# A change to a kernel

A Trainium2 kernel in raw Bass. Each change is traced through the code before it is run; then its result is given, and at the end why.

## The inputs

From the reference program:

~~~python
D_MODEL = 1024
BATCH = 1
SEQ = 512
DEPTH = 1
N_Q_HEADS = 16
N_KV_HEADS = 4
HEAD_DIM = 64
WINDOW = 128
ATTN_BLOCK = WINDOW
SSD_EXPAND = 2
D_INNER = SSD_EXPAND * D_MODEL
SSD_HEAD_DIM = 64
N_SSD_HEADS = D_INNER // SSD_HEAD_DIM
N_SSD_GROUPS = 4
D_STATE = 128
SSD_CONV = 4
CHUNK = 128
D_FF = 2816
FFN_CONV = 3
EPS = 1e-5
NEG = -1e30
Q_DIM = N_Q_HEADS * HEAD_DIM
KV_DIM = N_KV_HEADS * HEAD_DIM
BC_DIM = N_SSD_GROUPS * D_STATE
XBC_DIM = D_INNER + 2 * BC_DIM
IN_SPLITS = (Q_DIM, KV_DIM, KV_DIM, D_INNER, XBC_DIM, N_SSD_HEADS, D_MODEL, D_MODEL)
IN_DIM = sum(IN_SPLITS)
kernel_name = "hybrid_swa_sink_ssd_convffn"
_drawn_inputs = setup_inputs
def setup_inputs(seed: int = 0) -> dict:
    key = jax.random.key(seed)
    ks = jax.random.split(key, 24)
    f32 = jnp.float32
    nrm = lambda k, shape, scale: jax.random.normal(k, shape, f32) * scale
    dt0 = jnp.exp(jax.random.uniform(ks[9], (DEPTH, N_SSD_HEADS), f32,
                                     jnp.log(0.001), jnp.log(0.1)))
    return {
        "x": nrm(ks[0], (BATCH, SEQ, D_MODEL), 1.0),
        "norm1_w": 1.0 + nrm(ks[1], (DEPTH, D_MODEL), 0.02),
        "w_in": nrm(ks[2], (DEPTH, D_MODEL, IN_DIM), D_MODEL ** -0.5),
        "b_gate": nrm(ks[3], (DEPTH, 2 * D_MODEL), 0.02),
        "attn_sinks": nrm(ks[4], (DEPTH, N_Q_HEADS), 0.5),
        "w_attn_o": nrm(ks[5], (DEPTH, Q_DIM, D_MODEL), Q_DIM ** -0.5),
        "ssd_conv_w": nrm(ks[6], (DEPTH, SSD_CONV, XBC_DIM), SSD_CONV ** -0.5),
        "ssd_conv_b": nrm(ks[7], (DEPTH, XBC_DIM), 0.02),
        "dt_bias": dt0 + jnp.log(-jnp.expm1(-dt0)),
        "a_log": jnp.log(jax.random.uniform(ks[10], (DEPTH, N_SSD_HEADS), f32, 1.0, 16.0)),
        "d_skip": 1.0 + nrm(ks[11], (DEPTH, N_SSD_HEADS), 0.02),
        "ssd_norm_w": 1.0 + nrm(ks[12], (DEPTH, D_INNER), 0.02),
        "w_ssd_o": nrm(ks[13], (DEPTH, D_INNER, D_MODEL), D_INNER ** -0.5),
        "w_out": nrm(ks[14], (DEPTH, D_MODEL, D_MODEL), D_MODEL ** -0.5),
        "norm2_w": 1.0 + nrm(ks[15], (DEPTH, D_MODEL), 0.02),
        "w_up": nrm(ks[16], (DEPTH, D_MODEL, 2 * D_FF), D_MODEL ** -0.5),
        "ffn_conv_w": nrm(ks[17], (DEPTH, FFN_CONV, 2 * D_FF), FFN_CONV ** -0.5),
        "ffn_conv_b": nrm(ks[18], (DEPTH, 2 * D_FF), 0.02),
        "w_down": nrm(ks[19], (DEPTH, D_FF, D_MODEL), D_FF ** -0.5),
        "final_norm_w": 1.0 + nrm(ks[20], (D_MODEL,), 0.02),
    }
def setup_inputs(seed=0):
    import zlib
    import numpy as np
    out = dict(_drawn_inputs(seed))
    spreads = {}
    factors = {'norm1_w': 3.161,
     'b_gate': 8.0,
     'attn_sinks': 28.496,
     'ssd_conv_b': 3.838,
     'd_skip': 62.704,
     'ssd_norm_w': 5.556,
     'norm2_w': 4.27,
     'ffn_conv_b': 4.311,
     'final_norm_w': 8.709}
    for name, (base, spread) in spreads.items():
        noise = np.random.default_rng([zlib.crc32(name.encode()), seed]).standard_normal(out[name].shape)
        drawn = base * np.exp(spread * noise) if base else spread * noise
        out[name] = __import__('jax').numpy.asarray(drawn.astype(out[name].dtype))
    for name, factor in factors.items():
        out[name] = (out[name] * factor).astype(out[name].dtype)
    return out
~~~

## The kernel

This version passes the check below. Parts that the changes do not touch are left out, as marked.

~~~python
import concourse.bass as bass
from concourse import mybir
from contextlib import ExitStack
F32 = mybir.dt.float32
F32R = mybir.dt.float32r
I32 = mybir.dt.int32
ALU = mybir.AluOpType
ACT = mybir.ActivationFunctionType
AX = mybir.AxisListType
P = 128
SEQ, D = 512, 1024
NT = SEQ // P
KT = D // P
HQ, HKV, HD = 16, 4, 64
GQ = HQ // HKV
DI = 2 * D
NH, NG, NS = 32, 4, 128
HG = NH // NG
TG = DI // NG // P
XBC = DI + 2 * NG * NS
FF = 2816
FT = FF // P
EPS = 1e-5
NEG = -1e30
# ... lines 25 to 33 left out
CH = 2048
VW = HKV * HD + NH
CHUNKS = [("vd", 0), ("vd", 1), ("k", 0)] + [("q", i) for i in range(4)]
# ... lines 37 to 43 left out
SO_BANK = (0, 2, 4, 0)
# ... lines 45 to 47 left out
AT = {ch: n for n, ch in enumerate(CHUNKS)}
UP0 = AT[("up", 0)]
UP_LOOP = (1, FT // 2 - 1)
def is_loop(kind, i):
    return kind == "up" and UP_LOOP[0] <= i // 2 < UP_LOOP[1]
def opens_loop(kind, i):
    return kind == "up" and i == 2 * UP_LOOP[0]
FORM_B = ("vd", "out", "down")
DONE = {}
_n = 0
# ... lines 58 to 66 left out
N_ATT = NT * HKV
N_SSD = NG * NT
SLOTS = {"PE": 2, "ACT": 3, "DVE": 3, "POOL": 1}
ATT_STAGES = (
    ("PE", "scores", 1), ("PE", "probs_t", 5), ("PE", "values", 7), ("ACT", "own_scores", 1),
    ("ACT", "exponentials", 4), ("ACT", "probs_t_out", 7), ("ACT", "attended_hi", 10),
    ("DVE", "mask_and_max", 1), ("DVE", "probabilities", 4), ("DVE", "probs_t_own", 7),
    ("DVE", "attended_lo", 10), ("POOL", "probs_t_prev", 2))
SSD_STAGES = (
    ("PE", "x_and_bc", 1), ("PE", "products", 4), ("PE", "sum_features", 7), ("ACT", "load_decay", -7),
    ("ACT", "end_decay", -4), ("ACT", "load_start_decay", 4), ("ACT", "bc_out", 1), ("ACT", "start_decay", 5),
    ("ACT", "squares", 7), ("ACT", "decay", 2), ("DVE", "end_decay", -4), ("DVE", "x_dt", 2),
    ("DVE", "decayed_cb", 3), ("DVE", "new_state", 5), ("DVE", "gated_y", 5), ("POOL", "x_skip_term", 1),
    ("POOL", "sum_tiles", 1), ("POOL", "mask_decay", -2))
RIDES = {}
def ride(engine, slot, what, n):
    RIDES.setdefault((engine, slot), []).append((n, what))
def first_unit(n):
    if n < N_SSD // 2:
        return 2 * AT[("ga", 0)] + 2.125 * n
    return 2 * AT[("xs", 6)] - 1 + 1.875 * (n - N_SSD // 2)
for _n in range(N_ATT):
    for _e, _w, _v in ATT_STAGES:
        ride(_e, int((2 * AT[("bc", 0)] - 4.5 + 1.5 * _n) * SLOTS[_e]) + _v, _w, _n)
for _n in range(N_SSD):
    for _e, _w, _v in SSD_STAGES:
        ride(_e, int(first_unit(_n) * SLOTS[_e]) + _v, _w, _n)
for _g in range(NG):
    _n = _g * NT + NT - 1
    _u = int(first_unit(_n)) + 4
    ride("PE", 2 * _u + 3, "spread_rms", _n)
    for _k in range(TG + 1):
        for _e in ("ACT", "DVE"):
            ride(_e, 3 * (_u + (_k if _g < NG - 1 else min(_k, 1))) + 2, "group_norm", (_g, _k))
_u = 2 * AT[("q", 1)] + 1
ride("PE", 2 * _u + 1, "cumulated_decay", -2)
ride("PE", 2 * _u + 5, "cumulated_decay", -1)
ride("ACT", 3 * _u + 2, "cumulated_decay", -2)
ride("DVE", 3 * _u + 8, "cumulated_decay", -1)
def rides_at(engine, c, u, slot=0):
    return sorted(RIDES.get((engine, SLOTS[engine] * (2 * c + u) + slot), []),
                  key=lambda r: r[0] if isinstance(r[0], int) else r[0][0] * NT + NT - 1.5)
def att_step(n):
    return 2 * (n // 8) + n % 2, (n % 8) // 2
def hybrid_layer(nc, x, norm1_w, w_in, b_gate, attn_sinks, w_attn_o, ssd_conv_w, ssd_conv_b, dt_bias,
# ... lines 112 to 114 left out
    with ctx:
        base = 16512
        def sb(name, shape, kb, dt=F32):
            return nc.alloc_sbuf_tensor_at(name, shape, dt, offset=base + int(kb * 1024))
# ... lines 119 to 143 left out
        S = sb("scores", [P, 2, GQ, P], 128)
# ... lines 145 to 148 left out
        ag_of = [sb(f"decay{i}", [P, 3, HG, P], o) for i, o in enumerate((128, 160))]
        xc_of = [sb(f"xdt{i}", [P, SEQ], o) for i, o in enumerate((140, 172))]
        xcd_of = [sb(f"xdt_decayed{i}", [P, SEQ], o) for i, o in enumerate((142, 174))]
        e2 = sb("decay_off", [P, TG, P], 176)
        st = sb("state", [P, SEQ], 178)
        yo = sb("y_off", [P, SEQ], 180)
        bncb = sb("b_nat_cb", [P, 2 * P], 182)
        gdiag = sb("group_rstd_diagonals", [P, NT, P], 203.5)
        sq1 = sb("y_sq_pair", [P, 2 * P], 205.5)
        sq2 = sb("y_sq_sum", [P, P], 206.5)
        mix_hi = sb("mix_hi", [P, KT, SEQ], 144, F32R)
        mix_lo = sb("mix_lo", [P, KT, SEQ], 160, F32R)
        h = sb("h", [P, NT, D], 0)
# ... lines 162 to 172 left out
        ident = sb("ident", [P, P], 192)
        ones = sb("ones", [P, P], 192.5)
        tri = sb("tri", [P, P], 193)
        ntri = sb("neg_tri", [P, P], 193.5)
        mprevT = sb("mask_prev_t", [P, P], 194)
        mprev = sb("mask_prev", [P, P], 194.5, I32)
        negt = sb("neg_tile", [P, P], 195)
        pcol = sb("param_cols", [P, 3, P], 195.5)
        small = sb("small", [P, 512], 197)
        dt = sb("dt", [P, NT, NH], 199)
        nacs = sb("neg_acs", [P, NT, NH], 199.5)
        ddt = sb("dt_decay", [P, 2, HG], 200)
        cdec = sb("chunk_decay", [P, 2, HG], 200.125)
# ... lines 186 to 192 left out
        PS = ctx.enter_context(nc.psum_tensor("banks", [P, 8, 512], F32))
        NX = XBC // P
        PARAM_SIZES = (5 * NX, 4 * FT + 32, 4 * FT)
        CW = lambda k, t: cwh[:, k * NX + t:k * NX + t + 1]
        CB = lambda t: cwh[:, 4 * NX + t:4 * NX + t + 1]
        bg0 = 4 * FT
        snw = pcol[:, 1, bg0 + 16:bg0 + 32]
        def FW(k, j, f):
            if j:
                return fwh[:, k, bass.ds(f, 1)]
            return pcol[:, 1 + k // 2, bass.ds((k % 2) * 2 * FT + f, 1)]
# ... lines 204 to 207 left out
        epsc = small[:, 68:69]
        dd8 = small[:, 72:80]
        fss, fsd, frs = small[:, 80:84], small[:, 84:88], small[:, 88:92]
        gsd, grs = small[:, 172:176], small[:, 176:180]
        fhs, fhb = small[:, 160:164], small[:, 164:168]
        hss, hsd, hrs = small[:, 92:96], small[:, 96:100], small[:, 100:104]
        acs_d = nc.dram_tensor("acs_scratch", [NH, SEQ], F32, kind="Internal").ap()
        mixa_d = nc.dram_tensor("mixa_scratch", [KT, P, SEQ], F32, kind="Internal").ap()
        gs_d = nc.dram_tensor("gs_scratch", [KT, P, SEQ], F32, kind="Internal").ap()
        PARAM_ROWS = [
# ... lines 218 to 229 left out
        def sem(name):
            return ctx.enter_context(nc.semaphore(name))
# ... lines 232 to 236 left out
        consts = sem("consts")
# ... lines 238 to 245 left out
        acs_mm, acs_ev, acs_out, acs_tp, acs_nat = [sem("acs_" + s) for s in ("mm", "copied", "stored", "t", "nat")]
# ... lines 247 to 255 left out
            "transposed", "pt", "ptc", "ptp", "pv", "hi", "lo")]
        d_ab = [sem(f"ssd_acs_in{i}") for i in range(3)]
        d_e2 = sem("ssd_acs2_in")
        (d_x, d_bc, d_bcs, d_seg, d_exp, d_m, d_e2x, d_dd, d_de, d_cd, d_ddt, d_xc, d_xcd, d_dxs, d_stm,
         d_mm, d_yo, d_yd, d_yx, d_y, d_sq, d_s1, d_s2, d_sum, d_stp) = [sem("ssd_" + s) for s in (
             "xs_t", "b_cb", "b_cb_copied", "seg", "exp", "m", "e2", "dd", "dexp", "cdec", "ddt", "xc", "xcd",
             "x_skip", "st_scaled", "diag", "yoff", "yadd", "yskip", "y", "sq", "sq1", "sq2", "sum", "state")]
        g_dg, g_bc = sem("gnorm_diagonals"), sem("gnorm_broadcast")
        g_sd, g_rs, g_w, g_hi, g_lo = [sem("gnorm_" + s) for s in ("root", "rstd", "weighted", "hi", "lo")]
        so_in = [sem(f"so_in{j}") for j in range(2)]
        so_g, so_a, so_hi, so_lo = [sem("so_" + s) for s in ("gated", "added", "hi", "lo")]
# ... lines 267 to 274 left out
        def down_tiles(i):
            sizes = (3, 3, 4, 4, 4, 4)
            kc = i % 6
            return sum(sizes[:kc]), sizes[kc]
# ... lines 279 to 281 left out
            def cols(w, k0, nk, c0, nc_):
                return w[k0 * P:(k0 + nk) * P, c0:c0 + nc_].rearrange("(t p) n -> p t n", p=P)
# ... lines 284 to 321 left out
        def tiles_in(c):
            kind, i = CHUNKS[c]
            if kind == "vd":
                return 4, VW
            if kind == "down":
                return down_tiles(i)[1], 512
            return (4, 512) if kind == "out" else (KT, 256)
        def halves(c):
            n, w = tiles_in(c)
            return (0, (n // 2) * w), ((n // 2) * w, n * w)
# ... lines 332 to 337 left out
        def first_pair(it):
            return isinstance(it, int) and it == 0
        def tile_of(buf, f):
            return buf[:, f, :] if isinstance(f, int) else buf[:, bass.ds(f, 1), :].rearrange("p one l -> p (one l)")
        block = ctx.enter_context(nc.Block())
        @block.sync
        def _(eng):
            def load_up(it, j):
                c = UP0 + j
                slot = raw[:, c % 2, :].rearrange("p (t n) -> p t n", t=KT)
                eng.wait_ge(w_split, 4 * it + 2 * (c - 1))
                src = w_up[0][:, bass.ds(256 * it + j * FF, 256)].rearrange("(t p) n -> p t n", p=P)
                eng.dma_start(slot, src).then_inc(w_in_slot[c % 2], 16)
            for c in range(len(CHUNKS)):
                if opens_loop(*CHUNKS[c]):
                    with eng.Fori(*UP_LOOP) as it:
                        for j in range(2):
                            load_up(it, j)
                if is_loop(*CHUNKS[c]):
                    continue
                for t in ((0, 1), (2, 3))[c] if c < 2 else ():
                    eng.dma_start(xnat[:, t, :], x[0, t * P:(t + 1) * P, :]).then_inc(x_in[t], 16)
                    if t == 0:
                        eng.dma_start(n1row[:, :], norm1_w[0].unsqueeze(0).broadcast_to([P, D])).then_inc(n1_in, 16)
                if c >= 2:
                    eng.wait_ge(w_split, 2 * (c - 1))
                for dst, src in chunk_dmas(c):
                    eng.dma_start(dst, src).then_inc(w_in_slot[c % 2], 16)
                if c == 1:
                    for dst, src in PARAM_ROWS:
                        eng.dma_start(dst, src).then_inc(params_in, 16)
                if c == AT[("so", (2, 1))]:
                    eng.wait_ge(gemm_done, DONE[AT[("gs", 3)]])
                    eng.dma_start(h[:, :, :], x[0].rearrange("(t p) n -> p t n", p=P)).then_inc(h_in, 16)
                if c == AT[("out", 3)]:
                    eng.wait_ge(gemm_done, DONE[AT[("so", (3, 1))]])
                    eng.dma_start(n2row[:, :], norm2_w[0].unsqueeze(0).broadcast_to([P, D])).then_inc(n2_in, 16)
                if c == AT[("down", 3)]:
                    eng.wait_ge(gemm_done, DONE[AT[("up", 21)]])
                    eng.dma_start(fnw[:, :], final_norm_w.unsqueeze(0).broadcast_to([P, D])).then_inc(fnw_in, 16)
            for t in range(NT):
                for nh in range(2) if t == NT - 1 else (slice(0, 2),):
                    eng.wait_ge(f_out, 2 * t + (1 if nh == 0 else 2))
                    cols = slice(0, D) if t < NT - 1 else slice(nh * 512, nh * 512 + 512)
                    eng.dma_start(out[0, t * P:(t + 1) * P, cols], fo[:, t, cols]).then_inc(f_st, 16)
            eng.wait_ge(f_st, 16 * (NT + 1))
        @block.gpsimd
        def _(eng):
            n = [0]
            def made(ins):
                n[0] += 1
                ins.then_inc(consts, 1)
            made(eng.memset(epsc, EPS))
            for t_, val in ((ident, 0.0), (ones, 1.0), (tri, 1.0), (ntri, 0.0), (mprevT, 1.0), (negt, NEG)):
                made(eng.memset(t_[:, :], val))
            made(eng.memset(f32(mprev[:, :]), 1.0))
            eng.wait_ge(consts, 8)
            made(eng.affine_select(out=ident[:, :], in_=ident[:, :], compare_op=ALU.not_equal, fill=1.0, base=0,
                                   pattern=[[-1, P]], channel_multiplier=1))
            made(eng.affine_select(out=tri[:, :], in_=tri[:, :], compare_op=ALU.is_ge, fill=0.0, base=0,
                                   pattern=[[1, P]], channel_multiplier=-1))
            made(eng.affine_select(out=ntri[:, :], in_=ntri[:, :], compare_op=ALU.is_ge, fill=NEG, base=0,
                                   pattern=[[1, P]], channel_multiplier=-1))
            made(eng.affine_select(out=mprevT[:, :], in_=mprevT[:, :], compare_op=ALU.is_gt, fill=0.0, base=0,
                                   pattern=[[-1, P]], channel_multiplier=1))
# ... lines 403 to 411 left out
            for c, (kind, i) in enumerate(CHUNKS):
# ... lines 413 to 424 left out
                for u in range(2):
# ... lines 426 to 431 left out
                    for n, what in rides_at("POOL", c, u):
# ... lines 433 to 436 left out
                            eng.tensor_tensor(ptp_of[n % 2][:, :, :], pt[:, :, :],
                                              mprevT[:, :].unsqueeze(1).broadcast_to([P, GQ, P]),
                                              ALU.mult).then_inc(a_ptp, 1)
                        elif what == "mask_decay":
                            g, cc = n // NT, n % NT
                            ag = ag_of[n // 8][:, n % 3, :, :]
                            eng.wait_ge(d_cd, n + 1)
                            eng.wait_ge(d_dd, n + 1)
                            eng.tensor_tensor(ag, ag, ntri[:, :].unsqueeze(1).broadcast_to([P, HG, P]),
                                              ALU.add).then_inc(d_seg, 1)
                        elif what == "x_skip_term":
                            g, cc = n // NT, n % NT
                            eng.wait_ge(d_x, n + 1)
                            eng.wait_ge(pcols, 11)
                            v_ = xs[:, TG * g:TG * g + TG, cc * P:(cc + 1) * P]
                            eng.tensor_tensor(v_, v_, dsk[:, TG * g:TG * g + TG].unsqueeze(2)
                                              .broadcast_to([P, TG, P]), ALU.mult).then_inc(d_dxs, 1)
                        elif what == "sum_tiles":
                            eng.wait_ge(d_sq, n + 1)
                            if n:
                                eng.wait_ge(d_s2, n)
                            eng.tensor_tensor(sq1[:, :], yo[:, 0:2 * P], yo[:, 2 * P:4 * P], ALU.add).then_inc(d_s1, 1)
                            eng.wait_ge(d_s1, n + 1)
                            if n:
                                eng.wait_ge(d_sum, n)
                            eng.tensor_tensor(sq2[:, :], sq1[:, 0:P], sq1[:, P:2 * P], ALU.add).then_inc(d_s2, 1)
        @block.scalar
        def _(eng):
            A = nc.scalar
            def split(c, pairs=0):
                eng.wait_ge(w_in_slot[c % 2], 16 * pairs + loads_before[c])
                if c >= 2:
                    eng.wait_ge(gemm_done, 4 * pairs + DONE[c - 2])
                for lo_, hi_ in halves(c):
                    A.activation(whi[:, c % 2, lo_:hi_], raw[:, c % 2, lo_:hi_], ACT.Copy).then_inc(w_rounded, 1)
            def norm_square(t, k, src, scratch, total, root):
                if k:
                    eng.wait_ge(n_sq, k)
                A.activation(scratch, src[:, t, :], ACT.Square, accum_out=total[:, t:t + 1]).then_inc(n_sq, 1)
                eng.wait_ge(n_sq, k + 1)
                A.activation(root[:, t:t + 1], total[:, t:t + 1], ACT.Sqrt, bias=epsc, scale=1.0 / D).then_inc(n_sd, 1)
            def norm_round(t, k, hi):
                for hf in range(2):
                    eng.wait_ge(n_tp, 2 * k + hf + 1)
                    A.activation(hi[:, hf * KT // 2:(hf + 1) * KT // 2, t * P:(t + 1) * P],
                                 PS[:, 4 + 2 * (t % 2) + hf, :].rearrange("p (k l) -> p k l", l=P),
                                 ACT.Copy).then_inc(n_hi, 1)
            def rides(c, u, slot):
                for n, what in rides_at("ACT", c, u, slot):
# ... lines 486 to 518 left out
                    elif what == "load_decay":
# ... lines 520 to 528 left out
                        eng.dma_start(ag_of[n // 8][:, n % 3, :, :],
                                      rows_.unsqueeze(0).broadcast_to([P, HG, P])).then_inc(d_ab[n % 3], 16)
                    elif what == "end_decay":
                        a_ = ag_of[n // 8][:, n % 3, :, :]
                        eng.wait_ge(d_ab[n % 3], 16 * (n // 3 + 1))
                        if n >= 2:
                            eng.wait_ge(d_y, n - 1)
                        A.activation(cdec[:, n % 2, :], a_[:, :, P - 1], ACT.Exp).then_inc(d_cd, 1)
                        eng.wait_ge(d_dd, n + 1)
                        A.activation(dd8, dd8, ACT.Exp).then_inc(d_de, 1)
                    elif what == "decay":
                        a_ = ag_of[n // 8][:, n % 3, :, :]
                        eng.wait_ge(d_seg, n + 1)
                        for hd in range(HG):
                            col = HG * (n // NT) + hd
                            ins = A.activation(a_[:, hd, :], a_[:, hd, :], ACT.Exp, bias=nacs[:, n % NT, col:col + 1])
                        ins.then_inc(d_exp, 1)
                    elif what == "load_start_decay":
                        g, cc = n // NT, n % NT
                        if n:
                            eng.wait_ge(d_y, n)
                        for hh in range(2):
                            src = acs_d[HG * g:HG * g + HG, cc * P:(cc + 1) * P].rearrange("(i two) l -> two i l", two=2)[hh]
                            eng.dma_start(e2[hh * HD:(hh + 1) * HD, :, :],
                                          src.unsqueeze(0).broadcast_to([HD, TG, P])).then_inc(d_e2, 16)
                    elif what == "bc_out":
                        eng.wait_ge(d_bc, n + 1)
                        if n:
                            eng.wait_ge(d_m, n)
                            eng.wait_ge(d_mm, n)
                        A.activation(bncb[:, :], PS[:, 3, 0:2 * P], ACT.Copy).then_inc(d_bcs, 1)
                    elif what == "start_decay":
                        eng.wait_ge(d_e2, 32 * (n + 1))
                        A.activation(e2[:, :, :], e2[:, :, :], ACT.Exp).then_inc(d_e2x, 1)
                    elif what == "squares":
                        g, cc = n // NT, n % NT
                        eng.wait_ge(d_y, n + 1)
                        A.activation(yo[:, :].rearrange("p (i l) -> p i l", i=TG),
                                     sz[:, TG * g:TG * g + TG, cc * P:(cc + 1) * P], ACT.Square).then_inc(d_sq, 1)
                    elif what == "group_norm":
                        gg, part = n
                        f = TG * gg + part - 1
                        if part == 0:
                            eng.wait_ge(d_sum, NT * (gg + 1))
                            if gg:
                                eng.wait_ge(g_w, TG * gg)
                            A.activation(gsd, PS[:, 3, 2 * P:2 * P + NT], ACT.Sqrt, bias=epsc, scale=1.0 / (TG * P)).then_inc(g_sd, 1)
                        else:
                            eng.wait_ge(g_w, f + 1)
                            A.activation(y_hi[:, f, :], sz[:, f, :], ACT.Copy).then_inc(g_hi, 1)
            def up_unit(it, j, u):
# ... lines 580 to 582 left out
                if not first_pair(it):
                    eng.wait_ge(u_lo if j else u_mul, 2 * it + (u - 1))
                A.activation(dst, PS[:, b, :], ACT.Identity, bias=FW(3, j, 2 * it + u),
                             scale=FW(2, j, 2 * it + u)).then_inc(u_acc, 1)
                if j:
                    eng.wait_ge(u_tap, 8 * it + 2 * (2 * j + u) + 2)
# ... lines 589 to 699 left out
        def _(eng):
            V = nc.vector
            def bcast(cols, n, width):
                return cols.unsqueeze(2).broadcast_to([P, n, width])
            def split(c, pairs=0):
                if c == 2:
                    eng.wait_ge(w_split, 4)
                for k, (lo_, hi_) in enumerate(halves(c)):
                    eng.wait_ge(w_rounded, 4 * pairs + (2 * c + k + 1))
                    V.tensor_tensor(wlo[:, c % 2, lo_:hi_], raw[:, c % 2, lo_:hi_], f32(whi[:, c % 2, lo_:hi_]),
                                    ALU.subtract).then_inc(w_split, 1)
            def norm_scale(t, k, src, root, inv, dst, row):
                eng.wait_ge(n_sd, k + 1)
                V.reciprocal(inv[:, t:t + 1], root[:, t:t + 1]).then_inc(n_rs, 1)
                eng.wait_ge(n_rs, k + 1)
                if t == 0:
                    eng.wait_ge(n2_in if k else n1_in, 16)
                if k >= 2:
                    eng.wait_ge(n_tp, 2 * (k - 1))
                V.scalar_tensor_tensor(out=dst[:, t % 2, :], in0=src[:, t, :], scalar=inv[:, t:t + 1], in1=row[:, :],
                                       op0=ALU.mult, op1=ALU.mult).then_inc(n_sc, 1)
            def norm_lo(t, k, hi, lo):
                for hf in range(2):
                    eng.wait_ge(n_hi, 2 * k + hf + 1)
                    part = (slice(0, P), slice(hf * KT // 2, (hf + 1) * KT // 2), slice(t * P, (t + 1) * P))
                    V.tensor_tensor(lo[part], PS[:, 4 + 2 * (t % 2) + hf, :].rearrange("p (k l) -> p k l", l=P),
                                    f32(hi[part]), ALU.subtract).then_inc(n_lo, 1)
            def final_tile(t):
                if t == 0:
                    eng.wait_ge(fnw_in, 16)
                eng.wait_ge(f_sd, t + 1)
                V.reciprocal(frs[:, t:t + 1], fsd[:, t:t + 1]).then_inc(f_rs, 1)
                eng.wait_ge(f_rs, t + 1)
                for nh in range(2):
                    half_ = slice(nh * 512, nh * 512 + 512)
                    V.scalar_tensor_tensor(out=fo[:, t, half_], in0=h[:, t, half_], scalar=frs[:, t:t + 1],
                                           in1=fnw[:, half_], op0=ALU.mult, op1=ALU.mult).then_inc(f_out, 1)
            n_yo = n_yx = n_stm = 0
            def rides(c, u, slot):
                nonlocal n_yo, n_yx, n_stm
                for n, what in rides_at("DVE", c, u, slot):
                    if what == "group_norm":
                        gg, part = n
                        f = TG * gg + part - 1
                        if part == 0:
                            eng.wait_ge(g_sd, gg + 1)
                            V.reciprocal(grs, gsd).then_inc(g_rs, 1)
                            eng.wait_ge(g_rs, gg + 1)
                            if gg:
                                eng.wait_ge(g_bc, gg)
                            V.tensor_tensor(gdiag[:, :, :], ident[:, :].unsqueeze(1).broadcast_to([P, NT, P]),
                                            bcast(grs, NT, P), ALU.mult).then_inc(g_dg, 1)
                        else:
                            eng.wait_ge(g_bc, gg + 1)
                            V.scalar_tensor_tensor(out=sz[:, f, :], in0=sz[:, f, :], scalar=snw[:, f:f + 1],
                                                   in1=PS[:, 7, :], op0=ALU.mult, op1=ALU.mult).then_inc(g_w, 1)
# ... lines 756 to 762 left out
                    if what == "cumulated_decay":
                        eng.wait_ge(acs_tp, 1)
                        V.tensor_scalar(nacs[:, :, :].rearrange("p t h -> p (t h)"), PS[:, 3, 0:NT * NH],
                                        -1.0, None, ALU.mult).then_inc(acs_nat, 1)
                    elif what == "mask_and_max":
                        g, b_ = att_step(n)
                        k = n % 2
                        snk_ = snk[:, GQ * g:GQ * g + GQ]
# ... lines 771 to 809 left out
                    elif what == "end_decay":
# ... lines 811 to 815 left out
                        if n >= 2:
                            eng.wait_ge(d_xcd, n - 1)
                        V.tensor_tensor(ddt[:, n % 2, :], dd8, dt[:, cc, hs], ALU.mult).then_inc(d_ddt, 1)
                    elif what == "x_dt":
                        eng.wait_ge(d_x, n + 1)
                        if n:
                            eng.wait_ge(d_mm, n)
                        xv = PS[:, 2, :].rearrange("p (h q) -> p h q", h=HG)
                        V.tensor_tensor(xc[:, :].rearrange("p (h q) -> p h q", h=HG), xv,
                                        bcast(dt[:, cc, hs], HG, HD), ALU.mult).then_inc(d_xc, 1)
                        eng.wait_ge(d_ddt, n + 1)
                        V.tensor_tensor(xcd[:, :].rearrange("p (h q) -> p h q", h=HG), xv,
                                        bcast(ddt[:, n % 2, :], HG, HD), ALU.mult).then_inc(d_xcd, 1)
                    elif what == "decayed_cb":
                        eng.wait_ge(d_bcs, n + 1)
                        eng.wait_ge(d_exp, n + 1)
                        V.tensor_tensor(ag, ag, bncb[:, P:2 * P].unsqueeze(1).broadcast_to([P, HG, P]), ALU.mult).then_inc(d_m, 1)
                    elif what == "new_state":
                        eng.wait_ge(d_mm, n + 1)
# ... lines 835 to 837 left out
                        elif cc < NT - 1:
                            V.tensor_tensor(sv, sv, bcast(cdec[:, n % 2, :], HG, HD), ALU.mult).then_inc(d_stm, 1)
                            n_stm += 1
                            eng.wait_ge(d_stm, n_stm)
                            V.tensor_tensor(st[:, :], st[:, :], PS[:, 6, :], ALU.add).then_inc(d_stp, 1)
                    elif what == "gated_y":
                        yv = yo[:, :].rearrange("p (i l) -> p i l", i=TG)
# ... lines 845 to 890 left out
            for c, (kind, i) in enumerate(CHUNKS):
# ... lines 892 to 901 left out
                if kind == "vd" and i == 1:
# ... lines 903 to 920 left out
                    X = dtr[:, :, :].rearrange("p t h -> p (t h)")
# ... lines 922 to 927 left out
                    def chained(ins):
                        nonlocal n_sp
                        n_sp += 1
                        ins.then_inc(spd, 1)
                        eng.wait_ge(spd, n_sp + 1)
# ... lines 933 to 1023 left out
        def _(eng):
            T = nc.tensor
            freed_by = {}
            def take(b, sem_, value):
                if b in freed_by:
                    eng.wait_ge(*freed_by[b])
                freed_by[b] = (sem_, value)
            def three(out_, w, m, first, last):
                T.matmul(out_, w[0], m[0], start=first, stop=False)
                T.matmul(out_, w[0], m[1], start=False, stop=False)
                return T.matmul(out_, w[1], m[0], start=False, stop=last)
            def norm_transposes(t, k, src):
                b = 4 + 2 * (t % 2)
                if k == 0:
                    eng.wait_ge(consts, 13)
                eng.wait_ge(n_sc, k + 1)
                for hf in range(2):
                    take(b + hf, n_lo, 2 * k + hf + 1)
                    for j in range(4):
                        kt = 4 * hf + j
                        ins = T.transpose(PS[:, b + hf, j * P:(j + 1) * P], src[:, t % 2, kt * P:(kt + 1) * P], ident[:, :])
                    ins.then_inc(n_tp, 1)
            def rides(c, u, slot):
                for n, what in rides_at("PE", c, u, slot):
                    g, cc = n // NT, n % NT
                    tok = slice(cc * P, (cc + 1) * P)
                    if what == "cumulated_decay" and n == -2:
                        eng.wait_ge(da_ready, 1)
                        take(2, acs_ev, 1)
                        for t in range(NT):
                            ins = T.matmul(PS[0:NH, 2, t * P:(t + 1) * P], sp[5][:, t * NH:(t + 1) * NH], tri[:, :],
                                           start=True, stop=True)
                        ins.then_inc(acs_mm, 1)
                    if what == "cumulated_decay" and n == -1:
                        eng.wait_ge(acs_ev, 1)
                        take(3, acs_nat, 1)
                        for t in range(NT):
                            ins = T.transpose(PS[:, 3, t * NH:(t + 1) * NH], acsT[:, t * P:(t + 1) * P],
                                              ident[0:NH, 0:NH])
                        ins.then_inc(acs_tp, 1)
                    if what == "scores" and n % 2 == 0:
                        g, b_ = att_step(n)
# ... lines 1066 to 1109 left out
                    if what == "products":
# ... lines 1111 to 1116 left out
                        if cc:
                            eng.wait_ge(d_stp, (NT - 1) * g + cc)
                            take(4, d_yd, n + 1)
                            for t in range(TG):
                                T.matmul(PS[:, 4, t * P:(t + 1) * P], st[:, t * P:(t + 1) * P],
                                         bc[:, NG + g, tok], start=True, stop=True)
                        eng.wait_ge(d_m, n + 1)
                        eng.wait_ge(d_xc, n + 1)
                        take(5, d_yd, n + 1)
                        for hd in range(HG):
                            o = (hd % 2) * HD
                            ins = T.matmul(PS[o:o + HD, 5, (hd // 2) * P:(hd // 2 + 1) * P],
                                           xc[:, hd * HD:(hd + 1) * HD], ag[:, n % 3, hd, :],
                                           start=True, stop=True)
                        ins.then_inc(d_mm, 1)
                    if what == "sum_features":
                        eng.wait_ge(d_s2, n + 1)
                        eng.wait_ge(*freed_by[3])
                        T.matmul(PS[:, 3, 2 * P + cc:2 * P + cc + 1], sq2[:, :], ones[:, 0:1], start=True,
                                 stop=True).then_inc(d_sum, 1)
                        if cc == NT - 1:
                            freed_by[3] = (g_sd, g + 1)
                    if what == "spread_rms":
                        eng.wait_ge(g_dg, g + 1)
                        take(7, g_w, TG * (g + 1))
                        T.matmul(PS[:, 7, :], ones[:, :], gdiag[:, :, :].rearrange("p c l -> p (c l)"), start=True,
                                 stop=True).then_inc(g_bc, 1)
            def unit(c, u, b, k0, mh, ml, first, last, tok):
                kind = CHUNKS[c][0]
                for kt in range(KT):
                    if kt == KT // 2:
                        rides(c, u, 0)
                    if u == 0 and tok.start == 0 and kt in (0, KT // 2):
                        eng.wait_ge(w_split, 2 * c + 1 + (kt > 0))
                    if kind == "so" and (k0 + kt) % TG == 0:
                        eng.wait_ge(g_lo, k0 + kt + TG)
                    w_ = slice(kt * 256 + u * P, kt * 256 + (u + 1) * P)
                    ins = three(PS[:, b, tok], (whi[:, c % 2, w_], wlo[:, c % 2, w_]),
                                (mh[:, k0 + kt, tok], ml[:, k0 + kt, tok]), first and kt == 0, last and kt == KT - 1)
                return ins
            def up_unit(it, j, u):
                c = UP0 + j
                eng.wait_ge(u_tap, 8 * it + 2 * (2 * j + u) - 6)
                for kt in range(KT):
                    if u == 0 and kt in (0, KT // 2):
                        eng.wait_ge(w_split, 4 * it + 2 * c + 1 + (kt > 0))
                    w_ = slice(kt * 256 + u * P, kt * 256 + (u + 1) * P)
                    ins = three(PS[:, 2 * j + u, :], (whi[:, c % 2, w_], wlo[:, c % 2, w_]),
                                (hn_hi[:, kt, :], hn_lo[:, kt, :]), kt == 0, kt == KT - 1)
                ins.then_inc(gemm_done, 1)
# ... lines 1167 to 1275 left out
_INS = ["x", "norm1_w", "w_in", "b_gate", "attn_sinks", "w_attn_o", "ssd_conv_w", "ssd_conv_b", "dt_bias",
        "a_log", "d_skip", "ssd_norm_w", "w_ssd_o", "w_out", "norm2_w", "w_up", "ffn_conv_w", "ffn_conv_b",
        "w_down", "final_norm_w"]
def kernel(**inputs):
# ... lines 1280 to 1285 left out
    for name in _INS:
        a = _np.ascontiguousarray(inputs[name])
        arrays[f"in_{name}"] = a
        args.append(nc.dram_tensor(f"in_{name}", a.shape, _mybir.dt.from_np(a.dtype), kind="ExternalInput").ap())
    out = nc.dram_tensor("out_0", (1, SEQ, D), F32, kind="ExternalOutput").ap()
# ... lines 1291 to 1294 left out
~~~

## The check

Each version is built for the chip and then run in the instruction-level simulator with its race detector on. The run must end, and the outputs must be finite and agree with the reference within bounds. A version can fail by a data race, a semaphore race, a deadlock, NaN or inf, wrong values, a read of memory that it has not written, or a refusal by the build. The simulator fills memory that was never written with NaN and refuses most reads of bytes that still belong to an earlier tile. The race detector takes semaphore waits and drains, with what follows from them, as order. Queue order serves between TensorE's matmuls and transposes, except in the row-tile case below; on another engine it does not order a compute instruction's write after an earlier compute instruction's read, whatever the distance. It also counts as data races, when nothing orders them, two engines on one PSUM bank and 32-partition quadrant, reads included; two matmuls from different row tiles of one tiling mode into one bank and quadrant; and two Pool instructions in which different Q7 cores both read or both write the same 16 partitions, the cores being counted from each operand's start partition. A wait on an engine's compute instruction covers its earlier compute instructions. Most reads of SBUF or PSUM bytes last written under another tensor's name are refused, padding included.

## Change 1, to the kernel above

~~~diff
--- before.py
+++ after.py
@@ -73,11 +73,11 @@
     ("DVE", "mask_and_max", 1), ("DVE", "probabilities", 4), ("DVE", "probs_t_own", 7),
     ("DVE", "attended_lo", 10), ("POOL", "probs_t_prev", 2))
 SSD_STAGES = (
-    ("PE", "x_and_bc", 1), ("PE", "products", 4), ("PE", "sum_features", 7), ("ACT", "load_decay", -7),
+    ("PE", "x_and_bc", 1), ("PE", "products", 4), ("ACT", "load_decay", -7),
     ("ACT", "end_decay", -4), ("ACT", "load_start_decay", 4), ("ACT", "bc_out", 1), ("ACT", "start_decay", 5),
     ("ACT", "squares", 7), ("ACT", "decay", 2), ("DVE", "end_decay", -4), ("DVE", "x_dt", 2),
-    ("DVE", "decayed_cb", 3), ("DVE", "new_state", 5), ("DVE", "gated_y", 5), ("POOL", "x_skip_term", 1),
-    ("POOL", "sum_tiles", 1), ("POOL", "mask_decay", -2))
+    ("DVE", "decayed_cb", 3), ("DVE", "new_state", 5), ("DVE", "gated_y", 5), ("POOL", "mask_cb", 0),
+    ("POOL", "x_skip_term", 1), ("POOL", "sum_tiles", 1))
 RIDES = {}
 def ride(engine, slot, what, n):
     RIDES.setdefault((engine, slot), []).append((n, what))
@@ -94,10 +94,13 @@
 for _g in range(NG):
     _n = _g * NT + NT - 1
     _u = int(first_unit(_n)) + 4
-    ride("PE", 2 * _u + 3, "spread_rms", _n)
+    _late = 1 if _g < NG - 1 else 0
+    ride("PE", 2 * int(first_unit(_n)) + 7, "sum_features", _n)
+    ride("PE", 2 * (_u + _late) + 3, "spread_rms", _n)
     for _k in range(TG + 1):
         for _e in ("ACT", "DVE"):
-            ride(_e, 3 * (_u + (_k if _g < NG - 1 else min(_k, 1))) + 2, "group_norm", (_g, _k))
+            _at = _u + (_k if _g < NG - 1 else min(_k, 1)) + (_late if _k else 0)
+            ride(_e, 3 * _at + 2, "group_norm", (_g, _k))
 _u = 2 * AT[("q", 1)] + 1
 ride("PE", 2 * _u + 1, "cumulated_decay", -2)
 ride("PE", 2 * _u + 5, "cumulated_decay", -1)
@@ -153,9 +156,8 @@
         st = sb("state", [P, SEQ], 178)
         yo = sb("y_off", [P, SEQ], 180)
         bncb = sb("b_nat_cb", [P, 2 * P], 182)
-        gdiag = sb("group_rstd_diagonals", [P, NT, P], 203.5)
+        sq2 = sb("y_sq_sums", [P, NT, P], 203.5)
         sq1 = sb("y_sq_pair", [P, 2 * P], 205.5)
-        sq2 = sb("y_sq_sum", [P, P], 206.5)
         mix_hi = sb("mix_hi", [P, KT, SEQ], 144, F32R)
         mix_lo = sb("mix_lo", [P, KT, SEQ], 160, F32R)
         h = sb("h", [P, NT, D], 0)
@@ -173,7 +175,6 @@
         ident = sb("ident", [P, P], 192)
         ones = sb("ones", [P, P], 192.5)
         tri = sb("tri", [P, P], 193)
-        ntri = sb("neg_tri", [P, P], 193.5)
         mprevT = sb("mask_prev_t", [P, P], 194)
         mprev = sb("mask_prev", [P, P], 194.5, I32)
         negt = sb("neg_tile", [P, P], 195)
@@ -210,6 +211,7 @@
         fss, fsd, frs = small[:, 80:84], small[:, 84:88], small[:, 88:92]
         gsd, grs = small[:, 172:176], small[:, 176:180]
         fhs, fhb = small[:, 160:164], small[:, 164:168]
+        acs = small[:, 192:192 + NT * NH]
         hss, hsd, hrs = small[:, 92:96], small[:, 96:100], small[:, 100:104]
         acs_d = nc.dram_tensor("acs_scratch", [NH, SEQ], F32, kind="Internal").ap()
         mixa_d = nc.dram_tensor("mixa_scratch", [KT, P, SEQ], F32, kind="Internal").ap()
@@ -256,11 +258,11 @@
             "transposed", "pt", "ptc", "ptp", "pv", "hi", "lo")]
         d_ab = [sem(f"ssd_acs_in{i}") for i in range(3)]
         d_e2 = sem("ssd_acs2_in")
-        (d_x, d_bc, d_bcs, d_seg, d_exp, d_m, d_e2x, d_dd, d_de, d_cd, d_ddt, d_xc, d_xcd, d_dxs, d_stm,
+        (d_x, d_bc, d_bcs, d_cbm, d_seg, d_exp, d_m, d_e2x, d_dd, d_de, d_cd, d_ddt, d_xc, d_xcd, d_dxs, d_stm,
          d_mm, d_yo, d_yd, d_yx, d_y, d_sq, d_s1, d_s2, d_sum, d_stp) = [sem("ssd_" + s) for s in (
-             "xs_t", "b_cb", "b_cb_copied", "seg", "exp", "m", "e2", "dd", "dexp", "cdec", "ddt", "xc", "xcd",
+             "xs_t", "b_cb", "b_cb_copied", "cb_masked", "seg", "exp", "m", "e2", "dd", "dexp", "cdec", "ddt", "xc", "xcd",
              "x_skip", "st_scaled", "diag", "yoff", "yadd", "yskip", "y", "sq", "sq1", "sq2", "sum", "state")]
-        g_dg, g_bc = sem("gnorm_diagonals"), sem("gnorm_broadcast")
+        g_bc = sem("gnorm_broadcast")
         g_sd, g_rs, g_w, g_hi, g_lo = [sem("gnorm_" + s) for s in ("root", "rstd", "weighted", "hi", "lo")]
         so_in = [sem(f"so_in{j}") for j in range(2)]
         so_g, so_a, so_hi, so_lo = [sem("so_" + s) for s in ("gated", "added", "hi", "lo")]
@@ -388,15 +390,13 @@
                 n[0] += 1
                 ins.then_inc(consts, 1)
             made(eng.memset(epsc, EPS))
-            for t_, val in ((ident, 0.0), (ones, 1.0), (tri, 1.0), (ntri, 0.0), (mprevT, 1.0), (negt, NEG)):
+            for t_, val in ((ident, 0.0), (ones, 1.0), (tri, 1.0), (mprevT, 1.0), (negt, NEG)):
                 made(eng.memset(t_[:, :], val))
             made(eng.memset(f32(mprev[:, :]), 1.0))
-            eng.wait_ge(consts, 8)
+            eng.wait_ge(consts, 7)
             made(eng.affine_select(out=ident[:, :], in_=ident[:, :], compare_op=ALU.not_equal, fill=1.0, base=0,
                                    pattern=[[-1, P]], channel_multiplier=1))
             made(eng.affine_select(out=tri[:, :], in_=tri[:, :], compare_op=ALU.is_ge, fill=0.0, base=0,
-                                   pattern=[[1, P]], channel_multiplier=-1))
-            made(eng.affine_select(out=ntri[:, :], in_=ntri[:, :], compare_op=ALU.is_ge, fill=NEG, base=0,
                                    pattern=[[1, P]], channel_multiplier=-1))
             made(eng.affine_select(out=mprevT[:, :], in_=mprevT[:, :], compare_op=ALU.is_gt, fill=0.0, base=0,
                                    pattern=[[-1, P]], channel_multiplier=1))
@@ -437,13 +437,10 @@
                             eng.tensor_tensor(ptp_of[n % 2][:, :, :], pt[:, :, :],
                                               mprevT[:, :].unsqueeze(1).broadcast_to([P, GQ, P]),
                                               ALU.mult).then_inc(a_ptp, 1)
-                        elif what == "mask_decay":
-                            g, cc = n // NT, n % NT
-                            ag = ag_of[n // 8][:, n % 3, :, :]
-                            eng.wait_ge(d_cd, n + 1)
-                            eng.wait_ge(d_dd, n + 1)
-                            eng.tensor_tensor(ag, ag, ntri[:, :].unsqueeze(1).broadcast_to([P, HG, P]),
-                                              ALU.add).then_inc(d_seg, 1)
+                        elif what == "mask_cb":
+                            eng.wait_ge(d_bcs, n + 1)
+                            eng.tensor_tensor(bncb[:, P:2 * P], bncb[:, P:2 * P], tri[:, :],
+                                              ALU.mult).then_inc(d_cbm, 1)
                         elif what == "x_skip_term":
                             g, cc = n // NT, n % NT
                             eng.wait_ge(d_x, n + 1)
@@ -457,9 +454,10 @@
                                 eng.wait_ge(d_s2, n)
                             eng.tensor_tensor(sq1[:, :], yo[:, 0:2 * P], yo[:, 2 * P:4 * P], ALU.add).then_inc(d_s1, 1)
                             eng.wait_ge(d_s1, n + 1)
-                            if n:
-                                eng.wait_ge(d_sum, n)
-                            eng.tensor_tensor(sq2[:, :], sq1[:, 0:P], sq1[:, P:2 * P], ALU.add).then_inc(d_s2, 1)
+                            g, cc = n // NT, n % NT
+                            if g:
+                                eng.wait_ge(d_sum, g)
+                            eng.tensor_tensor(sq2[:, cc, :], sq1[:, 0:P], sq1[:, P:2 * P], ALU.add).then_inc(d_s2, 1)
         @block.scalar
         def _(eng):
             A = nc.scalar
@@ -538,11 +536,13 @@
                         A.activation(dd8, dd8, ACT.Exp).then_inc(d_de, 1)
                     elif what == "decay":
                         a_ = ag_of[n // 8][:, n % 3, :, :]
+                        for hd in range(HG):
+                            col = (n % NT) * NH + HG * (n // NT) + hd
+                            ins = A.activation(a_[:, hd, :], a_[:, hd, :], ACT.Relu, bias=acs[:, col:col + 1],
+                                               scale=-1.0)
+                        ins.then_inc(d_seg, 1)
                         eng.wait_ge(d_seg, n + 1)
-                        for hd in range(HG):
-                            col = HG * (n // NT) + hd
-                            ins = A.activation(a_[:, hd, :], a_[:, hd, :], ACT.Exp, bias=nacs[:, n % NT, col:col + 1])
-                        ins.then_inc(d_exp, 1)
+                        A.activation(a_, a_, ACT.Exp, scale=-1.0).then_inc(d_exp, 1)
                     elif what == "load_start_decay":
                         g, cc = n // NT, n % NT
                         if n:
@@ -569,10 +569,10 @@
                         gg, part = n
                         f = TG * gg + part - 1
                         if part == 0:
-                            eng.wait_ge(d_sum, NT * (gg + 1))
+                            eng.wait_ge(d_sum, gg + 1)
                             if gg:
                                 eng.wait_ge(g_w, TG * gg)
-                            A.activation(gsd, PS[:, 3, 2 * P:2 * P + NT], ACT.Sqrt, bias=epsc, scale=1.0 / (TG * P)).then_inc(g_sd, 1)
+                            A.activation(gsd, PS[:, 7, 0:NT], ACT.Sqrt, bias=epsc, scale=1.0 / (TG * P)).then_inc(g_sd, 1)
                         else:
                             eng.wait_ge(g_w, f + 1)
                             A.activation(y_hi[:, f, :], sz[:, f, :], ACT.Copy).then_inc(g_hi, 1)
@@ -743,12 +743,9 @@
                         f = TG * gg + part - 1
                         if part == 0:
                             eng.wait_ge(g_sd, gg + 1)
-                            V.reciprocal(grs, gsd).then_inc(g_rs, 1)
-                            eng.wait_ge(g_rs, gg + 1)
                             if gg:
                                 eng.wait_ge(g_bc, gg)
-                            V.tensor_tensor(gdiag[:, :, :], ident[:, :].unsqueeze(1).broadcast_to([P, NT, P]),
-                                            bcast(grs, NT, P), ALU.mult).then_inc(g_dg, 1)
+                            V.reciprocal(grs, gsd).then_inc(g_rs, 1)
                         else:
                             eng.wait_ge(g_bc, gg + 1)
                             V.scalar_tensor_tensor(out=sz[:, f, :], in0=sz[:, f, :], scalar=snw[:, f:f + 1],
@@ -764,6 +761,7 @@
                         eng.wait_ge(acs_tp, 1)
                         V.tensor_scalar(nacs[:, :, :].rearrange("p t h -> p (t h)"), PS[:, 3, 0:NT * NH],
                                         -1.0, None, ALU.mult).then_inc(acs_nat, 1)
+                        V.tensor_copy(acs, PS[:, 3, 0:NT * NH]).then_inc(acs_nat, 1)
                     elif what == "mask_and_max":
                         g, b_ = att_step(n)
                         k = n % 2
@@ -827,7 +825,7 @@
                         V.tensor_tensor(xcd[:, :].rearrange("p (h q) -> p h q", h=HG), xv,
                                         bcast(ddt[:, n % 2, :], HG, HD), ALU.mult).then_inc(d_xcd, 1)
                     elif what == "decayed_cb":
-                        eng.wait_ge(d_bcs, n + 1)
+                        eng.wait_ge(d_cbm, n + 1)
                         eng.wait_ge(d_exp, n + 1)
                         V.tensor_tensor(ag, ag, bncb[:, P:2 * P].unsqueeze(1).broadcast_to([P, HG, P]), ALU.mult).then_inc(d_m, 1)
                     elif what == "new_state":
@@ -1035,7 +1033,7 @@
             def norm_transposes(t, k, src):
                 b = 4 + 2 * (t % 2)
                 if k == 0:
-                    eng.wait_ge(consts, 13)
+                    eng.wait_ge(consts, 11)
                 eng.wait_ge(n_sc, k + 1)
                 for hf in range(2):
                     take(b + hf, n_lo, 2 * k + hf + 1)
@@ -1056,7 +1054,7 @@
                         ins.then_inc(acs_mm, 1)
                     if what == "cumulated_decay" and n == -1:
                         eng.wait_ge(acs_ev, 1)
-                        take(3, acs_nat, 1)
+                        take(3, acs_nat, 2)
                         for t in range(NT):
                             ins = T.transpose(PS[:, 3, t * NH:(t + 1) * NH], acsT[:, t * P:(t + 1) * P],
                                               ident[0:NH, 0:NH])
@@ -1131,16 +1129,18 @@
                         ins.then_inc(d_mm, 1)
                     if what == "sum_features":
                         eng.wait_ge(d_s2, n + 1)
-                        eng.wait_ge(*freed_by[3])
-                        T.matmul(PS[:, 3, 2 * P + cc:2 * P + cc + 1], sq2[:, :], ones[:, 0:1], start=True,
-                                 stop=True).then_inc(d_sum, 1)
-                        if cc == NT - 1:
-                            freed_by[3] = (g_sd, g + 1)
+                        take(7, g_sd, g + 1)
+                        for c_ in range(NT):
+                            ins = T.matmul(PS[:, 7, c_:c_ + 1], sq2[:, c_, :], ones[:, 0:1],
+                                           start=True, stop=True)
+                        ins.then_inc(d_sum, 1)
                     if what == "spread_rms":
-                        eng.wait_ge(g_dg, g + 1)
+                        eng.wait_ge(g_rs, g + 1)
                         take(7, g_w, TG * (g + 1))
-                        T.matmul(PS[:, 7, :], ones[:, :], gdiag[:, :, :].rearrange("p c l -> p (c l)"), start=True,
-                                 stop=True).then_inc(g_bc, 1)
+                        for c_ in range(NT):
+                            ins = T.transpose(PS[:, 7, c_ * P:(c_ + 1) * P],
+                                              grs[:, c_:c_ + 1].broadcast_to([P, P]), ident[:, :])
+                        ins.then_inc(g_bc, 1)
             def unit(c, u, b, k0, mh, ml, first, last, tok):
                 kind = CHUNKS[c][0]
                 for kt in range(KT):
~~~

### Trace

1. The diff, hunk by hunk.
- Stages: per-step `sum_features` and Pool `mask_decay` go; Pool `mask_cb` enters at 0.
- Rides: `sum_features` once per group at PE slot `2 * int(first_unit(_n)) + 7`; `spread_rms` and norm parts 1 to 4 move one unit later for g < 3.
- Buffers: `gdiag` and `ntri` go; `sq2` becomes [P, 4, P] at 203.5; `acs` is `small[:, 192:320]`.
- Semaphores: `d_cbm` new, `g_dg` gone.
- Pool set-up: `consts` 8 to 7 and 13 to 11.
- Pool: `mask_cb` multiplies `bncb[:, P:2P]` by `tri`; `sq2[:, cc, :]` guarded by `d_sum` g.
- ACT: decay becomes Relu then Exp; the group root reads bank 7, columns 0:4.
- DVE: no diagonals; `acs` copy added; `decayed_cb` waits `d_cbm`.
- PE: `take(3, acs_nat, 2)`; four N=1 matmuls into bank 7; four transposes of a broadcast `grs` column.

2. Constants. Memsets: 1 + 5 + 1 = 7, matching the wait. Old total: 8 memsets + 4 selects shown + 1 unshown = 13; new: 7 + 3 + 1 = 11, matching `norm_transposes`. The unshown Pool lines (403 to 411) may hold another count; no printed line contradicts 11.

3. Decay arithmetic. `a_[p, hd, l]` holds acs at l, and the bias column is acs at s = p, so Relu gives max(acs_s − acs_l, 0) and Exp with scale −1 gives exp(min(acs_l − acs_s, 0)). Cumulated decay falls along the sequence, so for l ≥ s this is the old value. For l < s it is 1, and the `tri` keep condition (l − p ≥ 0) makes CB zero there. No infinity can arise. Column `(n % NT) * NH + HG * (n // NT) + hd` for n=0 starts at 0, for n=6 (g=1, cc=2) at 72, for n=15 at 96 + 24 = 120; the last is 127. In range, same layout as `nacs`.

4. Who wrote `acs` before ACT reads it? DVE copies it in `cumulated_decay`, then later runs `end_decay`, whose `d_dd` ACT awaits with `eng.wait_ge(d_dd, n + 1)` before decay n. A wait covers DVE's earlier instructions. Bank 3 is released at `acs_nat` 2, after both DVE reads. Whether columns 192 to 319 of `small` serve another name in omitted lines cannot be seen; printed ones stop at 180.

5. The removed `mask_decay` carried waits on `d_cd` and `d_dd`. DVE's read of the last column remains covered by ACT's own `d_dd` wait. The other reader is ACT itself: `A.activation(cdec..., a_[:, :, P - 1], ACT.Exp)`, then Relu overwrites `a_` with no `d_cd` wait. Queue order does not cover a write after an earlier ACT read. Does another wait?

6. For n ≥ 1 the chain is as follows. `ddt` reads `dd8` after ACT's Exp, so DVE's `end_decay` must have awaited `d_de` n+1 (the line is among 811 to 815). That ACT Exp follows the `cdec` read. Within each half, DVE's `gated_y` n−1 lies at s−2 to s, since s advances by 5 to 7 slots per step, after DVE's `end_decay` n at s−4. ACT's `squares` n−1 lies at s to s+2, waits `d_y` n, and comes before decay n at s+2; equal slots sort by n. For n=3, s=19: DVE 15 then 17, ACT squares 19, decay 21. So the read is ordered.

7. For n=0 no earlier squares exist. `end_decay` is four slots before chunk ga0, at unit −2, slot 2; decay 0 is unit 0, slot 2. ACT's `bc_out` waits `d_bc` 1, which PE posts at unit 0, slot 1, after at least half of that unit; the unit waits `w_split` for ga0. DVE's split of ga0 needs ACT's `w_rounded`; if either split is issued after unit −2, slot 2, this closes the order. The placement of `split` in the chunk loops is left out; double-buffered `whi` (split c waits `DONE[c - 2]`) makes a late placement likely. This stays the weakest point.

8. Relu to Exp in place: the last Relu increments `d_seg`, and ACT waits `d_seg` n+1 before Exp. DVE then waits `d_exp`. Closed.

9. `mask_cb`. ACT writes `bncb`, `d_bcs` n+1 releases Pool, `d_cbm` n+1 releases DVE, and `d_m` n guards the next `bc_out`. Both operands are SBUF, legal for Pool. Could Pool's order deadlock? The tightest pair is n=8 to 9, where int steps by 1: `sum_tiles` 8 and `mask_cb` 9 share a unit, the former first. It needs squares 8 at ACT s8+7, and `gated_y` 8 at DVE s8+5; `decayed_cb` 9 is DVE s8+8. No cycle.

10. Group sums. Pool writes `sq2[:, 0..3]`; PE waits `d_s2` 4, 8, 12, 16, covering all four tiles. Group 1's first write waits `d_sum` 1, one increment per group: the last is 3 for group 3. `sq1` still waits `d_s2` n. `sq2` spans 203.5 to 205.5, ending where `sq1` starts. An omitted DVE wait on `d_sum` for `yo` would matter, but none is printed.

11. Bank 7. `take(7, g_sd, g + 1)` first waits for the previous owner; ACT awaits `d_sum` g+1 and reads four columns; DVE's reciprocal posts `g_rs`; PE then takes the bank again, waiting `g_sd`, and posts `g_bc` for the weighting. The next group's sum waits `g_w` 4(g+1). With group 0, part 4 is at fu(3)+9 units and the next sum near fu(3)+11.5, so no inversion. Each N=1 matmul has start and stop; as the Trainium skill's PSUM page has it, `first_mm` clears bits and not data, so earlier columns survive.

12. Transpose: `in.T @ identity` with in[k, i] = grs[k, c] gives out[i, j] = grs[j, c] on every partition, what the ones-by-diagonal product gave. The operand is fp32 SBUF with a zero step; partitions come from dim 0, as the SBUF page requires. Each output is 128 columns of one bank. `grs` is rewritten only after `g_bc` gg, `gsd` only after `g_w` TG·gg. Part 1 for g < 3 sits at unit _u+2, slot 2, behind PE slot 1 of that unit; for g=3 both stay at _u+1.

13. Weighing: values, counts and banks agree throughout. The riskiest new access is ACT's Relu over the column `cdec` reads; `squares` through `d_y` closes it from n=1, and `d_bc` after `w_split` probably closes n=0. The forecast is a pass, with a data race there as the leading alternative.

Verdict before the run: it passes the check (chance of passing: 73 in 100).

### Result

The version passed the check. It also gave the right result on a Trainium2 chip.

## Why change 1 passed

A near version failed with a data race:

~~~text
PsumBankConflict: PSUM bank conflict (core 0): Activation READ(banks) and the earlier PE WRITE(banks) both use PSUM bank 3, partitions 0-31, and nothing orders them: the earlier instruction is PE instruction #1432 and engine Activation is only synchronized with PE instructions through #1416.
Prior Instruction I-5662 :  PE Matmult out=[dt.float32@banks_set+1795:[[4096, 128], [1, 1]]] in=[dt.float32@ones_112_set:[[128, 128], [1, 1]], dt.float32@y_sq_sums_95_set+384:[[512, 128], [1, 128]]] start_tensor_calc=True stop_tensor_calc=True tile_size=(128, 128) tile_position=(0, 0)  update:S[ssd_sum]++1
[cut]
~~~

From that version to this one:

~~~diff
--- before.py
+++ after.py
@@ -573,5 +573,5 @@
                             if gg:
                                 eng.wait_ge(g_w, TG * gg)
-                            A.activation(gsd, PS[:, 3, 2 * P:2 * P + NT], ACT.Sqrt, bias=epsc, scale=1.0 / (TG * P)).then_inc(g_sd, 1)
+                            A.activation(gsd, PS[:, 7, 0:NT], ACT.Sqrt, bias=epsc, scale=1.0 / (TG * P)).then_inc(g_sd, 1)
                         else:
                             eng.wait_ge(g_w, f + 1)
@@ -1130,8 +1130,7 @@
                     if what == "sum_features":
                         eng.wait_ge(d_s2, n + 1)
-                        if g:
-                            eng.wait_ge(g_sd, g)
+                        take(7, g_sd, g + 1)
                         for c_ in range(NT):
-                            ins = T.matmul(PS[:, 3, 2 * P + c_:2 * P + c_ + 1], sq2[:, c_, :], ones[:, 0:1],
+                            ins = T.matmul(PS[:, 7, c_:c_ + 1], sq2[:, c_, :], ones[:, 0:1],
                                            start=True, stop=True)
                         ins.then_inc(d_sum, 1)
~~~

The easiest break was the group sum's PSUM write. In the near version `sum_features` wrote `PS[:, 3, 2 * P + c_:...]` behind only `eng.wait_ge(d_s2, n + 1)` and `if g: eng.wait_ge(g_sd, g)`. The message's `banks_set+1795` is 3·512 + 259, so bank 3, column 2P + 3, with `y_sq_sums_95_set+384` = tile 3: the last of the four matmuls.

The reader is likely `bc_out` of the next step, which reads `PS[:, 3, 0:2 * P]`. For n = 4, `x_and_bc` rides one PE slot before the sum of n = 3, so `d_bc` covers PE only up to an instruction before #1432, as "through #1416" reports. The group root waits on `d_sum` and is thereby ordered. Disjoint columns do not help: the Trainium skill's PSUM page and the message both count by bank and quadrant.

The kernel before the change wrote the same bank, but behind `eng.wait_ge(*freed_by[3])`, which waits for the last holder's recorded release.

This version moves both the sums and the root's read to bank 7. `take(7, g_sd, g + 1)` waits for the former holder; the root waits on `d_sum`; `spread_rms` then takes the bank after `g_sd`, and the next sum waits on `g_w`. The bank keeps one holder at a time.

The trace in hindsight. Step 11 decided it: it follows bank 7 from `take` through `d_sum`, `g_sd` and `g_w`, the chain the near version lacked. Steps 2, 4, 6, 7 and 10 lean on left-out lines. In step 6 the argument covers neighbours inside one half; n = 8, the first step of the second half, depends on the unprinted chunk order, so step 13's closing "from n=1" is unproved there. The pass settles in the simulator the doubts over the `consts` count of 11, the unseen part of `small`, and the ACT read before the Relu at n = 0 and n = 8. The chip run gave the right result.

To carry over. When a matmul is moved to another slot or its wait is rewritten, check that it still waits for the last reader of its whole PSUM bank, including readers of other columns whose semaphore was raised by an earlier PE instruction.
